# A change to a kernel

A Trainium2 kernel in Tile for eight cores. Each change is traced through the code before it is run; then its result is given, and at the end why.

## The inputs

From the reference program:

~~~python
D_MODEL = 2048
BATCH = 1
SEQ = 256
DEPTH = 1
GLA_HEADS = 4
GLA_DK = D_MODEL // (2 * GLA_HEADS)
GLA_DV = D_MODEL // GLA_HEADS
GLA_RANK = 16
GLA_TAU = 16.0
GLA_CHUNK = 64
FOX_HEADS = 8
FOX_DH = 128
FOX_BLOCK = 128
D_FF = 5632
CONV_W = 3
PLE_DIM = 256
LN_EPS = 1e-5
RMS_EPS = 1e-6
ALPHA = (2 * DEPTH) ** 0.25
BETA = (8 * DEPTH) ** -0.25
GLA_QK = GLA_HEADS * GLA_DK
GLA_V = GLA_HEADS * GLA_DV
FOX_W = FOX_HEADS * FOX_DH
SPLITS = (GLA_QK, GLA_QK, GLA_V, GLA_V, GLA_RANK,
          FOX_W, FOX_W, FOX_W, FOX_HEADS,
          D_MODEL, D_MODEL)
N_IN = sum(SPLITS)
kernel_name = "hybrid_gla_fox_gated_merge_deepnorm"
_drawn_inputs = setup_float32
def setup_float32(seed: int = 0) -> dict:
    key = jax.random.key(0)
    ks = jax.random.split(key, 24)
    f32 = jnp.float32
    def nrm(k, shape, scale):
        return jax.random.normal(k, shape, f32) * scale
    L = DEPTH
    return {
        "x": nrm(ks[0], (BATCH, SEQ, D_MODEL), 1.0),
        "p": nrm(ks[1], (DEPTH, BATCH, SEQ, PLE_DIM), 1.0),
        "w_in": nrm(ks[2], (L, D_MODEL, N_IN), D_MODEL ** -0.5),
        "w_gla_lr": nrm(ks[3], (L, GLA_RANK, GLA_QK), GLA_RANK ** -0.5),
        "b_gla_lr": nrm(ks[4], (L, GLA_QK), 0.1),
        "gla_norm_g": 1.0 + nrm(ks[5], (L, GLA_DV), 0.02),
        "b_forget": jax.random.uniform(ks[6], (L, FOX_HEADS), f32, 1.0, 5.0),
        "w_branch_gla": nrm(ks[7], (L, GLA_V, D_MODEL), GLA_V ** -0.5),
        "w_branch_fox": nrm(ks[8], (L, FOX_W, D_MODEL), FOX_W ** -0.5),
        "w_out": nrm(ks[9], (L, D_MODEL, D_MODEL), BETA * D_MODEL ** -0.5),
        "ln1_g": 1.0 + nrm(ks[10], (L, D_MODEL), 0.02),
        "ln1_b": nrm(ks[11], (L, D_MODEL), 0.02),
        "w_gate": nrm(ks[12], (L, D_MODEL, D_FF), D_MODEL ** -0.5),
        "w_up": nrm(ks[13], (L, D_MODEL, D_FF), D_MODEL ** -0.5),
        "conv_w": nrm(ks[14], (L, CONV_W, D_FF), CONV_W ** -0.5),
        "conv_b": nrm(ks[15], (L, D_FF), 0.02),
        "w_down": nrm(ks[16], (L, D_FF, D_MODEL), BETA * D_FF ** -0.5),
        "ln2_g": 1.0 + nrm(ks[17], (L, D_MODEL), 0.02),
        "ln2_b": nrm(ks[18], (L, D_MODEL), 0.02),
        "w_ple_gate": nrm(ks[19], (L, D_MODEL, D_MODEL), D_MODEL ** -0.5),
        "w_ple_proj": nrm(ks[20], (L, PLE_DIM, D_MODEL), BETA * PLE_DIM ** -0.5),
    }
def setup_float32(seed=0):
    import zlib
    import numpy as np
    out = dict(_drawn_inputs(seed))
    spreads = {}
    factors = {'w_gla_lr': 3.426,
     'b_gla_lr': 8.0,
     'gla_norm_g': 8.0,
     'ln1_g': 2.847,
     'ln1_b': 2.868,
     'conv_b': 8.0,
     'ln2_g': 2.95,
     'ln2_b': 2.962}
    for name, (base, spread) in spreads.items():
        noise = np.random.default_rng([zlib.crc32(name.encode()), seed]).standard_normal(out[name].shape)
        drawn = base * np.exp(spread * noise) if base else spread * noise
        out[name] = __import__('jax').numpy.asarray(drawn.astype(out[name].dtype))
    for name, factor in factors.items():
        out[name] = (out[name] * factor).astype(out[name].dtype)
    return out
def setup_inputs():
    return {k: jnp.asarray(v).astype(jnp.bfloat16) for k, v in setup_float32(0).items()}
~~~

## The kernel

This version passes the check below. Parts that the changes do not touch are left out, as marked.

~~~python
import numpy as np
from concourse import mybir, bass
BF = mybir.dt.bfloat16
F32 = mybir.dt.float32
ACTF = mybir.ActivationFunctionType
OP = mybir.AluOpType
ALPHA = 2.0 ** 0.25
ALL8 = ("core_a", "core_b", "hbm")
def input_shard_spec():
    last8 = (None, None, ALL8)
    vec8 = (None, ALL8)
    return {
        "w_gla_lr": (None, None, ("core_a", "core_b")),
        "b_gla_lr": (None, ("core_a", "core_b")),
        "gla_norm_g": (None, "hbm"),
        "w_branch_gla": last8,
        "w_branch_fox": last8,
        "w_out": last8,
        "ln1_g": vec8,
        "ln1_b": vec8,
        "w_gate": last8,
        "w_up": last8,
# ... lines 23 to 30 stand in the diff
def kernel(tc, ins, outs):
    nc = tc.nc
    PE, V, S, G, SP = nc.tensor, nc.vector, nc.scalar, nc.gpsimd, nc.sync
    groups = [list(range(8))]
    eye = np.eye(128, dtype=np.float32)
    tri = np.triu(np.ones((128, 128), np.float32))
    low = np.where(tri.T > 0, 0.0, -1e30).astype(np.float32)
    cst_np = np.concatenate([eye, tri, low], axis=1)
    pair_np = np.zeros((8, 8, 128), np.float32)
# ... lines 40 to 45 stand in the diff
    with tc.sbuf_pool(name="sb", bufs=1) as sb, tc.sbuf_pool(name="ar", bufs=1) as ar, \
            tc.psum_pool(name="ps", bufs=1) as pp, tc.manual_schedule():
# ... lines 48 to 54 stand in the diff
            base, size, used = regions[where]
            if new:
                used = 0
            n = int(np.prod(shape[1:])) * (2 if dt == BF else 4)
            n = (n + 31) // 32 * 32
            assert used + n <= size, (where, name, used, n, size)
            regions[where][2] = used + n
            return ar.tile(shape, dt, name=name, offset=base + used, tag=f"ar_{name}")
        def acc():
            return pp.tile([128, 512], F32, name="acc", tag="acc", bufs=4)
        def sm():
            return pp.tile([128, 512], F32, name="sm", tag="sm", bufs=2)
        def tpb():
            return pp.tile([128, 1024], BF, name="tpb", tag="tp", bufs=2)
        def xs(X):
            return slice(X * 128, (X + 1) * 128)
        H = range(2)
        SS8 = [T(f"SS8{X}", [8, 128], F32) for X in H]
        OF = [T(f"OF{X}", [128, 8, 128]) for X in H]
        OG = [T(f"OG{X}", [128, 8, 2, 128]) for X in H]
        MG = [T(f"MG{X}", [128, 8, 2, 128]) for X in H]
        XG = [T(f"XG{X}", [128, 8, 2, 128]) for X in H]
        X2G = XG
        LNS = [[T(f"LNS{n}{X}", [8, 256], F32) for X in H] for n in H]
# ... lines 79 to 82 left out
        with tc.collective(replica_groups=groups, shared_outs=shared, sems=30) as cc:
            sems = list(cc.sems)
            def send(dst, src, pat):
                s = sems.pop()
                inc = cc.remote_dma_broadcast_einops(dst, src, remote_sem=s, repeat=pat)
                cc.wait_inc(s, inc, acquire=[dst])
            S.preload_act_table_set("natural_log_exp_and_others")
            pid = SP.partition_id()
            vpid = V.partition_id()
            apid = S.partition_id()
            pair = pid >> 1
            sync = mybir.DependencyInfo(mybir.DependencyClass.Sync, mybir.DependencyReason.DATA)
            loads = []
            def load(dst, src, after=None, window=None):
                d = SP.dma_start(out=dst, in_=src)
                if after is not None:
                    tc.add_manual_dep(d.ins, after.ins.name, sync, reason="meter")
                elif window and len(loads) >= window:
                    tc.add_manual_dep(d.ins, loads[-window].ins.name, sync, reason="meter")
                loads.append(d)
                return d
            def kview(src):
                return src.rearrange("(j p) c -> p j c", p=128)
            def load_k(dst, src, parts=2, **kw):
                n = dst.shape[1] // parts
                for i in range(parts):
                    load(dst[:, i * n:(i + 1) * n], src[:, i * n:(i + 1) * n], **kw)
            cst = T("cst", [128, 384])
            G.dma_start(out=cst[:], in_=cst_d[:, :])
            xr = A("XR", "xr", [128, 2, 2048])
# ... lines 113 to 128 stand in the diff
            WGR = A("GR", "WGR", [128, 16, 256])
            WMA = A("MA", "WMA", [128, 16, 256])
# ... lines 131 to 151 stand in the diff
            ones = T("ones", [128, 128])
            V.memset(ones[:], 1.0)
            onesf = T("onesf", [128, 128], F32)
            V.memset(onesf[:], 1.0)
# ... lines 156 to 162 stand in the diff
            for t in H:
                V.memset(AT[t][:], 0.0)
            Uf = T("Uf", [128, 128], F32)
# ... lines 166 to 174 stand in the diff
            pT = T("pT", [128, 2, 256])
            xT = A("XT", "xT", [128, 16, 256])
            AX = T("AX", [128, 2, 256], F32)
            def x_transpose(X, h):
                t = tpb()
                for j in range(8):
                    c = (h * 8 + j) * 128
                    PE.transpose(t[:, j * 128:(j + 1) * 128], xr[:, X, c:c + 128], idb)
                V.tensor_copy(xT[:, h * 8:h * 8 + 8, xs(X)], t[:].rearrange("p (j t) -> p j t", j=8))
            def late_params():
                for nm, o in (("conv_w", crow[0:3, :]),):
                    S.dma_start(out=o, in_=ins[nm][0])
                S.dma_start(out=crow[3:4, :], in_=ins["conv_b"][:, :])
                S.dma_start(out=sel[:], in_=pair_d[:, bass.ds(apid * 128, 128)])
                S.dma_start(out=pr[:], in_=ins["p"][0, 0].rearrange("(t p) c -> p t c", p=128))
                S.dma_start(out=WPP[:], in_=ins["w_ple_proj"][0].rearrange("(j p) c -> p j c", p=128))
            def params_1():
                t = tpb()
                for h in H:
                    PE.transpose(t[:, h * 6:h * 6 + 6], prow[:, xs(h)], cst[0:6, 0:6])
                V.tensor_copy(PC[:], t[:, 0:12].rearrange("p (h c) -> p h c", h=2))
            def params_2():
                t = tpb()
                for j in range(5):
                    c = j * 128 if j < 4 else 576
                    PE.transpose(t[:, j * 4:j * 4 + 4], crow[:, c:c + 128], cst[0:4, 0:4])
                PE.transpose(t[64:128, 20:24], crow[:, 512:576], cst[0:4, 0:4])
                V.tensor_copy(CC[:, 0:5, :], t[:, 0:20].rearrange("p (h c) -> p h c", h=5))
                V.tensor_copy(CC[64:128, 5, :], t[64:128, 20:24])
                t = tpb()
                for h in H:
# ... lines 206 to 240 stand in the diff
                for d in H:
                    V.tensor_scalar(la[X][:, d, :], pu[:, xs(d)], PC[:, d, 0:1], -160.0, OP.add, OP.max)
                V.scalar_tensor_tensor(tb[X][:], la[X][:], -1.0, la[X][:], OP.mult, OP.min)
                S.activation(tb[X][:], tb[X][:], ACTF.Exp)
                S.activation(tb[X][:], tb[X][:], ACTF.Ln, bias=1.0)
                V.scalar_tensor_tensor(la[X][:], la[X][:], 0.0, tb[X][:], OP.min, OP.subtract)
                for d in H:
                    V.tensor_tensor_scan(B[:, d, xs(X)], onesf[:], la[X][:, d, :],
                                         0.0 if X == 0 else B[:, d, 127:128], OP.mult, OP.add)
                if X == 0:
                    V.tensor_scalar(BX[:, :, 0:1], B[:, :, 127:128], 1.0 / 16, None, OP.mult)
                    V.tensor_scalar(BX[:, :, 1:2], B[:, :, 127:128], -1.0 / 16, None, OP.mult)
            def decay_e(X):
                V.tensor_tensor(tb[X][:].rearrange("p d (g s) -> p (d g) s", s=16),
                                B[:, :, xs(X)].rearrange("p d (g s) -> p d g s", s=16),
                                B[:, :, xs(X)].rearrange("p d (g s) -> p d g s", s=16)[:, :, :, 7:8]
                                .to_broadcast([128, 2, 8, 16]), OP.subtract)
                S.activation(EQ[X][:], tb[X][:], ACTF.Exp, scale=1.0 / 16)
                for d in H:
# ... lines 260 to 276 stand in the diff
                V.tensor_scalar(nl[:], nl[:], -1.0, 0.0, OP.mult, OP.max)
                V.tensor_tensor(nl[:], nl[:], nt[:], OP.add)
                for X in H:
                    V.tensor_copy(NLb[:, X, :], nl[:, X:X + 1].to_broadcast([128, 128]))
            def proj(X, ws, name="acc"):
                p = acc()
                for i, (w, c) in enumerate(ws):
# ... lines 284 to 295 stand in the diff
                k = p[:, 256:512].rearrange("p (d t) -> p d t", d=2)
                V.scalar_tensor_tensor(QT[X][:], q, 1.0 / 16, EQ[X][:], OP.mult, OP.mult)
                S.copy(KS[X][:], k)
                if X == 1:
                    V.scalar_tensor_tensor(QX[:], q, 1.0 / 16, EX[1][:], OP.mult, OP.mult)
                else:
                    V.tensor_tensor(KX[:], k, EX[0][:], OP.mult)
                for d in H:
                    for h in H:
                        w = 64 * (h + 1)
                        o = KE[X][:, d, h * 4:h * 4 + 4, 0:w]
                        V.tensor_tensor(o, o, KS[X][:, d, 0:w].unsqueeze(1).to_broadcast([128, 4, w]), OP.mult)
            def fqk(X):
                p = proj(X, ((WF, 0), (WF, 1)))
                S.activation(FQ[:, X, :], p[:, 0:128], ACTF.Copy, scale=128.0 ** -0.5)
                S.copy(FK[:, X, :], p[:, 128:256])
            def sigmoid(out, src, tmp):
                V.tensor_scalar(tmp, src, -40.0, None, OP.max)
# ... lines 314 to 321 stand in the diff
                for c in H:
                    V.scalar_tensor_tensor(GS[X][:, c, :], p[:, xs(c)], PC[:, c, 1:2], GS[X][:, c, :], OP.mult, OP.mult)
            SG = [T(f"SG{X}", [128, 4, 128], F32) for X in H]
# ... lines 325 to 332 stand in the diff
            def fox_scores(X):
                w = 128 * (X + 1)
                ps = sm()
                PE.matmul(ps[:, 0:w], lhsT=FQ[:, X, :], rhs=FK[:].rearrange("p x t -> p (x t)")[:, 0:w], start=True, stop=False)
                PE.matmul(ps[:, 0:128], lhsT=NLb[:, 0, :], rhs=Uf[:], start=False, stop=False)
                if X == 1:
                    PE.matmul(ps[:, 128:256], lhsT=NLb[:, 0, :], rhs=onesf[:], start=False, stop=False)
                    PE.matmul(ps[:, 128:256], lhsT=NLb[:, 1, :], rhs=Uf[:], start=False, stop=False)
                PE.matmul(ps[:, X * 128:w], lhsT=idb, rhs=LOW, start=False, stop=True)
                V.tensor_reduce(mx[:, X:X + 1], ps[:, 0:w], mybir.AxisListType.X, OP.max, negate=True)
                S.activation(P[:, X, 0:w], ps[:, 0:w], ACTF.Exp, bias=mx[:, X:X + 1], accum_out=su[:, X:X + 1])
                V.reciprocal(su[:, X:X + 1], su[:, X:X + 1])
                V.tensor_scalar(P[:, X, 0:w], P[:, X, 0:w], su[:, X:X + 1], None, OP.mult)
            def fox_pt(X):
                t = tpb()
                for s in range(X + 1):
                    PE.transpose(t[:, xs(s)], P[:, X, xs(s)], idb)
                V.tensor_copy(PT[:, X:2 * X + 1, :], t[:, 0:128 * (X + 1)].rearrange("p (i t) -> p i t", i=X + 1))
            def fox_out(X):
                po = sm()
                for s in range(X + 1):
# ... lines 354 to 362 stand in the diff
                for g in range(8):
                    for d in H:
                        PE.matmul(pt[:, g * 16:g * 16 + 16], lhsT=KE[X][:, d, g, :],
                                  rhs=QT[X][:, d, g * 16:g * 16 + 16], start=(d == 0), stop=(d == 1))
                V.copy_predicated(AT[X][:], Ui[:], pt[:, 0:128])
                if X == 1:
                    px = sm()
                    for d in H:
                        PE.matmul(px[:, 0:128], lhsT=KX[:, d, :], rhs=QX[:, d, :], start=(d == 0), stop=(d == 1))
                    S.copy(AT[2][:], px[:, 0:128])
            def gla_o(X):
                pg = acc()
                for c in H:
                    if X == 1:
                        PE.matmul(pg[:, xs(c)], lhsT=VV[:, 0, xs(c)], rhs=AT[2][:], start=True, stop=False)
                    PE.matmul(pg[:, xs(c)], lhsT=VV[:, X, xs(c)], rhs=AT[X][:], start=(X == 0), stop=True)
                o = pg[:, 0:256].rearrange("p (c t) -> p c t", c=2)
                S.activation(sq[X][:], o, ACTF.Square)
                V.tensor_tensor(GO[X][:], o, GS[X][:], OP.mult)
            def gla_ss(X):
                pss = sm()
                for c in H:
                    PE.matmul(pss[0:1, 0:128], lhsT=ones[:, 0:1], rhs=sq[X][:, c, :], start=(c == 0), stop=(c == 1))
                V.tensor_copy(ssr[X][:], pss[0:1, 0:128])
                send(SS8[X][:], ssr[X][:], "R p f -> S (R p) f")
            def gla_norm(X):
                p8 = sm()
                PE.matmul(p8[:, 0:128], lhsT=sel[:], rhs=SS8[X][:], start=True, stop=True)
                S.activation(rs[X][:], p8[:, 0:128], ACTF.Ln, scale=1.0 / 512, bias=epsr[:, 0:1])
# ... lines 392 to 444 stand in the diff
            def branch(X):
                pf = acc()
                for c in H:
                    for r in range(8):
                        PE.matmul(pf[:, xs(c)], lhsT=WBF[:, r, xs(c)], rhs=OF[X][:, r, :], start=(r == 0), stop=(r == 7))
                V.tensor_tensor(t2[:], pf[:, 0:256].rearrange("p (c t) -> p c t", c=2), SG[X][:, 2:4, :], OP.mult)
                pg = acc()
                for c in H:
                    for k in range(16):
                        PE.matmul(pg[:, xs(c)], lhsT=WBG[:, k, xs(c)], rhs=OG[X][:, k // 2, k % 2, :],
                                  start=(k == 0), stop=(k == 15))
                V.tensor_tensor(t1[:], pg[:, 0:256].rearrange("p (c t) -> p c t", c=2), SG[X][:, 0:2, :], OP.mult)
                V.tensor_tensor(MS[:, X], t1[:], t2[:], OP.add)
                send(MG[X][:], MS[:, X], "R p c t -> S p R c t")
            Z = [A("MB", f"Z{X}", [128, 2, 128], F32, new=(X == 0)) for X in H]
            ZZ = [A("MB", f"ZZ{X}", [128, 2, 2, 128]) for X in H]
            X1 = [A("XT", f"X1{X}", [128, 2, 128]) for X in H]
            X2 = [T(f"X2{X}", [128, 2, 128]) for X in H]
            AXX = [A("MB", f"AXX{X}", [128, 2, 128], F32) for X in H]
            PPj = A("MB", "PPj", [128, 2, 256], F32)
            rows = [[A("XT", f"row{n}{X}", [1, 256], F32) for X in H] for n in H]
            def ln_z(X, psum, resid):
                V.tensor_tensor(Z[X][:], resid, psum[:, 0:256].rearrange("p (c t) -> p c t", c=2), OP.add)
                V.tensor_copy(ZZ[X][:, :, 0, :], Z[X][:])
                S.activation(ZZ[X][:, :, 1, :], Z[X][:], ACTF.Square)
            def ln_stats(n, X):
                st = sm()
                for c in H:
                    PE.matmul(st[0:1, 0:256], lhsT=ones[:, 0:1], rhs=ZZ[X][:, c].rearrange("p a t -> p (a t)"),
# ... lines 474 to 476 left out
            def ln_apply(n, X, out, dst):
                st = sm()
                PE.matmul(st[:, 0:256], lhsT=onesf[0:8, :], rhs=LNS[n][X][:], start=True, stop=True)
# ... lines 480 to 482 left out
                V.tensor_scalar(mu[:], st[:, 0:128], 1.0 / 2048, None, OP.mult)
                V.tensor_tensor(va[:], mu[:], mu[:], OP.mult)
                V.scalar_tensor_tensor(va[:], st[:, 128:256], 1.0 / 2048, va[:], OP.mult, OP.subtract)
                V.tensor_scalar(va[:], va[:], 0.0, None, OP.max)
                S.activation(va[:], va[:], ACTF.Ln, bias=epsr[:, 1:2])
                S.activation(va[:], va[:], ACTF.Exp, scale=-0.5)
                V.tensor_tensor(z[:], z[:], mu[:].unsqueeze(1).to_broadcast([128, 2, 128]), OP.subtract)
                V.tensor_tensor(z[:], z[:], va[:].unsqueeze(1).to_broadcast([128, 2, 128]), OP.mult)
                for c in H:
                    V.tensor_scalar(out[:, c, :], z[:, c, :], PC[:, c, 2 + 2 * n:3 + 2 * n], PC[:, c, 3 + 2 * n:4 + 2 * n],
                                    OP.mult, OP.add)
                send(dst[:], out[:], "R p c t -> S p R c t")
            po = [None, None]
            def out_mm(X, c):
                if c == 0:
                    po[X] = acc()
                for k in range(16):
                    PE.matmul(po[X][:, xs(c)], lhsT=WO[:, k, xs(c)], rhs=MG[X][:, k // 2, k % 2, :],
                              start=(k == 0), stop=(k == 15))
            def ple_proj():
                for X in H:
                    p = acc()
                    for j in H:
                        PE.matmul(p[:, 0:256], lhsT=pT[:, j, xs(X)], rhs=WPP[:, j, :], start=(j == 0), stop=(j == 1))
                    S.activation(PPj[:, X, :], p[:, 0:256], ACTF.Copy, scale=0.5)
            branch(0)
            branch(1)
            out_mm(0, 0)
            out_mm(0, 1)
            ln_z(0, po[0], AX[:, :, 0:128])
            out_mm(1, 0)
            ln_stats(0, 0)
            out_mm(1, 1)
            ln_z(1, po[1], AX[:, :, 128:256])
            ple_proj()
            ln_apply(0, 0, X1[0], XG[0])
            ln_stats(0, 1)
            GB = A("MA", "GB", [128, 6, 258], F32, new=True)
            V.memset(GB[:, :, 0:2], 0.0)
            def up_tile(X, col, i):
                p = acc()
                for k in range(16):
                    PE.matmul(p[:, 0:128], lhsT=WGA[i][:, k, col:col + 128], rhs=XG[X][:, k // 2, k % 2, :],
                              start=(k == 0), stop=(k == 15))
                return p
            def conv_h(X, j, ps, gp, up, h):
                c0 = 2 + X * 128
                S.copy(GB[ps, j, c0:c0 + 128], gp)
                y = T("y", [128, 128], F32, bufs=2)
                V.tensor_scalar(y[ps, :], GB[ps, j, c0 - 2:c0 + 126], CC[ps, j, 0:1], CC[ps, j, 3:4], OP.mult, OP.add)
# ... lines 533 to 547 stand in the diff
                u5 = A("GR", f"u5{X}", [128, 128], F32)
                u4 = A("GR", f"u4{X}", [128, 128], F32)
                S.copy(u5[hi, :], pu[lo, 0:128])
                S.copy(u4[lo, :], pu[hi, 0:128])
                S.copy(u4[hi, :], pm[lo, 0:128])
                h5 = T("h", [128, 128], BF, bufs=4)
                conv_h(X, 5, hi, pm[hi, 0:128], u5[hi, :], h5)
                send(HG[X][5][hi], h5[hi, :], "R p t -> S p R t")
                pg = up_tile(X, 256, 2)
                h4 = T("h", [128, 128], BF, bufs=4)
                conv_h(X, 4, full, pg[:, 0:128], u4[:], h4)
                send(HG[X][4], h4[:], "R p t -> S p R t")
            wd = ins["w_down"][0].rearrange("(r q) c -> q r c", q=704)
            WD = [A(n, f"WD{j}", [128, 8, 256], new=(w == 0))
# ... lines 562 to 574 stand in the diff
            for j in range(1, 4):
                up_full(0, j)
            up_rest(0)
            for X in H:
                V.tensor_scalar(AXX[X][:], X1[X][:], ALPHA, None, OP.mult)
            for j in range(4):
                up_full(1, j)
            up_rest(1)
            S.preload_act_table_set("natural_log_exp_and_others")
            def down(X, c, js):
                if c == 0 and js[0] == 0:
                    po[X] = acc()
                for j in js:
                    for r in range(8):
                        w, q = (WD[j], full) if j < 5 else (WDR, hi)
                        PE.matmul(po[X][:, xs(c)], lhsT=w[q, r, xs(c)], rhs=HG[X][j][q, r, :],
                                  start=(j == 0 and r == 0), stop=(j == 5 and r == 7))
            def ple(X):
                t = tpb()
                for c in H:
                    PE.transpose(t[:, xs(c)], X2[X][:, c, :], idb)
                xo = T("xo", [128, 256], F32, bufs=2)
                V.tensor_tensor(xo[:], t[:, 0:256], PPj[:, X, :], OP.add)
                p = acc()
                for k in range(16):
                    PE.matmul(p[:, 0:256], lhsT=X2G[X][:, k // 2, k % 2, :], rhs=WPL[:, k, :],
                              start=(k == 0), stop=(k == 15))
                sg = T("sg", [128, 256], F32, bufs=2)
                S.activation(sg[:], p[:, 0:256], ACTF.Tanh, scale=0.5)
                V.tensor_tensor(sg[:], sg[:], PPj[:, X, :], OP.mult)
                ov = T("ov", [128, 256], BF, bufs=2)
                V.tensor_tensor(ov[:], sg[:], xo[:], OP.add)
                og = OG[X][:].rearrange("p r c t -> p r (c t)")
                send(og, ov[:], "R p c -> S p R c")
                SP.dma_start(out=outs[0][0, xs(X), :], in_=OG[X][:].rearrange("p r c t -> p (r c t)"))
# ... lines 610 to 621 left out
            S.preload_act_table_set("exp_and_others")
            for X in H:
                ple(X)
~~~

## The check

Each version is built for the chip and then run in the instruction-level simulator with its race detector on. The run must end, and the outputs must be finite and agree with the reference within bounds. A version can fail by a data race, a semaphore race, a deadlock, NaN or inf, wrong values, a read of memory that it has not written, or a refusal by the build. The simulator fills memory that was never written with NaN and refuses most reads of bytes that still belong to an earlier tile. Tile gives a tile its slot at its first write; tiles of one tag take their slots in the order in which the code first writes them, while other ready work may be reordered; a deadlock over slots is found when the kernel is built. The race detector takes semaphore waits and drains, with what follows from them, as order. Queue order serves between TensorE's matmuls and transposes, except in the row-tile case below; on another engine it does not order a compute instruction's write after an earlier compute instruction's read, whatever the distance. It also counts as data races, when nothing orders them, two engines on one PSUM bank and 32-partition quadrant, reads included; two matmuls from different row tiles of one tiling mode into one bank and quadrant; and two Pool instructions in which different Q7 cores both read or both write the same 16 partitions, the cores being counted from each operand's start partition. A wait on an engine's compute instruction covers its earlier compute instructions. Most reads of SBUF or PSUM bytes last written under another tensor's name are refused, padding included.

## Change 1, to the kernel above

~~~diff
--- before.py
+++ after.py
@@ -23,8 +23,6 @@
         "conv_w": last8,
         "conv_b": vec8,
         "w_down": last8,
-        "ln2_g": vec8,
-        "ln2_b": vec8,
         "w_ple_gate": last8,
         "w_ple_proj": last8,
     }
@@ -40,6 +38,7 @@
     for k in range(8):
         for r in range(8):
             pair_np[k, r, :] = float(k // 2 == r // 2)
+    oh_d = nc.inline_tensor(np.eye(8, dtype=np.float32), "oh_np")
     cst_d = nc.inline_tensor(cst_np, "cst_np")
     pair_d = nc.inline_tensor(pair_np.reshape(8, 1024), "pair_np")
     w_in = ins["w_in"][0]
@@ -48,7 +47,7 @@
         def T(name, shape, dt=BF, bufs=None):
             return sb.tile(shape, dt, name=name, tag=name, bufs=bufs)
         regions = {}
-        for nm, b in (("VF", 13056), ("Q", 8192), ("K", 8192), ("F", 8192), ("GR", 8192), ("MA", 8192), ("MB", 8192),
+        for nm, b in (("VF", 12288), ("Q", 8192), ("K", 8192), ("F", 8192), ("GR", 8192), ("MA", 8192), ("MB", 8192),
                       ("XR", 8192), ("XT", 8192), ("G0", 16384), ("G1", 16384), ("G2", 12288)):
             regions[nm] = [sum(v[1] for v in regions.values()), b, 0]
         def A(where, name, shape, dt=BF, new=False):
@@ -113,16 +112,14 @@
             x_in = ins["x"][0]
             for h in H:
                 load(xr[:, 0, h * 1024:(h + 1) * 1024], x_in[0:128, h * 1024:(h + 1) * 1024])
-            WVF = A("VF", "WVF", [128, 16, 408])
-            for k in (0, 8):
-                ks = slice(k, k + 8)
-                load(WVF[:, ks, 0:256], kview(w_in[:, bass.ds(pid * 256 + 2048, 256)])[:, ks])
-                load(WVF[:, ks, 256:384], kview(w_in[:, bass.ds(pid * 128 + 8208, 128)])[:, ks])
-                load(WVF[:, ks, 384:400], kview(w_in[:, 6144:6160])[:, ks])
-                load(WVF[:, ks, 400:408], kview(w_in[:, 9232:9240])[:, ks])
-                if k == 0:
-                    for h in H:
-                        load(xr[:, 1, h * 1024:(h + 1) * 1024], x_in[128:256, h * 1024:(h + 1) * 1024])
+            WGF = T("WGF", [128, 16, 40])
+            V.memset(WGF[:, :, 16:32], 0.0)
+            load(WGF[:, :, 0:16], kview(w_in[:, 6144:6160]))
+            load(WGF[:, :, 32:40], kview(w_in[:, 9232:9240]))
+            for h in H:
+                load(xr[:, 1, h * 1024:(h + 1) * 1024], x_in[128:256, h * 1024:(h + 1) * 1024])
+            WV = A("VF", "WV", [128, 16, 256])
+            WFV = A("VF", "WFV", [128, 16, 128])
             WQ = A("Q", "WQ", [128, 16, 256])
             WK = A("K", "WK", [128, 16, 256])
             WF = A("F", "WF", [128, 16, 256])
@@ -131,21 +128,30 @@
             WMB = A("MB", "WMB", [128, 16, 256])
             load_k(WQ, kview(w_in[:, bass.ds(pair * 256, 256)]))
             load_k(WK, kview(w_in[:, bass.ds(pair * 256 + 1024, 256)]))
+            load_k(WV, kview(w_in[:, bass.ds(pid * 256 + 2048, 256)]))
             load_k(WF[:, :, 0:128], kview(w_in[:, bass.ds(pid * 128 + 6160, 128)]))
             load_k(WF[:, :, 128:256], kview(w_in[:, bass.ds(pid * 128 + 7184, 128)]))
+            load_k(WFV, kview(w_in[:, bass.ds(pid * 128 + 8208, 128)]))
             load_k(WGR, kview(w_in[:, bass.ds(pid * 256 + 4096, 256)]))
             load_k(WMA, kview(w_in[:, bass.ds(pid * 256 + 9240, 256)]))
             load_k(WMB, kview(w_in[:, bass.ds(pid * 256 + 11288, 256)]))
             WBF = T("WBF", [128, 8, 256])
-            load_k(WBF, kview(ins["w_branch_fox"][0]), 1)
-            WBG = A("XR", "WBG", [128, 16, 256], new=True)
+            load_k(WBF, kview(ins["w_branch_fox"][0]), 1, window=2)
+            gpid = G.partition_id()
             prow = T("prow", [6, 256])
             for i, nm in enumerate(["b_gla_lr", "gla_norm_g", "ln1_g", "ln1_b", "ln2_g", "ln2_b"]):
-                G.dma_start(out=prow[i:i + 1, :], in_=ins[nm][:, :])
-            bfr = T("bfr", [1, 8])
-            G.dma_start(out=bfr[:], in_=ins["b_forget"][:, :])
-            WLR = T("WLR", [16, 256])
-            G.dma_start(out=WLR[:], in_=ins["w_gla_lr"][0])
+                src = ins[nm][:, :] if i < 4 else ins[nm][:, bass.ds(gpid * 256, 256)]
+                G.dma_start(out=prow[i:i + 1, :], in_=src)
+                if i == 0:
+                    WLR = T("WLR", [16, 256])
+                    G.dma_start(out=WLR[:], in_=ins["w_gla_lr"][0])
+                    bfc = T("bfc", [40, 1], F32)
+                    G.dma_start(out=bfc[32:40, :], in_=ins["b_forget"].rearrange("o f -> f o"))
+                    oh = T("oh", [40, 1], F32)
+                    S.dma_start(out=oh[32:40, :], in_=oh_d[:, bass.ds(apid, 1)])
+            grow = T("grow", [32, 128])
+            G.dma_start(out=grow[0:16, :], in_=ins["ln2_g"][0].rearrange("(j p) -> j p", p=128))
+            G.dma_start(out=grow[16:32, :], in_=ins["ln2_b"][0].rearrange("(j p) -> j p", p=128))
             idb = cst[:, 0:128]
             U = cst[:, 128:256]
             LOW = cst[:, 256:384]
@@ -156,7 +162,7 @@
             epsr = T("epsr", [128, 2], F32)
             V.memset(epsr[:, 0:1], 1e-6)
             V.memset(epsr[:, 1:2], 1e-5)
-            KE = [A("G0", f"KE{t}", [128, 2, 8, 128]) for t in H]
+            KE = [A("G1", f"KE{t}", [128, 2, 8, 128]) for t in H]
             for t in H:
                 V.memset(KE[t][:, :, 0:4, 64:128], 0.0)
             AT = [T(f"AT{t}", [128, 128]) for t in range(3)]
@@ -166,9 +172,9 @@
             V.tensor_copy(Uf[:], U)
             Ui = T("Ui", [128, 128], mybir.dt.int32)
             V.tensor_copy(Ui[:], U)
-            crow = T("crow", [4, 704])
+            crow = A("G0", "crow", [4, 704])
             sel = T("sel", [8, 128], F32)
-            pr = T("pr", [128, 2, 256])
+            pr = A("G0", "pr", [128, 2, 256])
             WPP = T("WPP", [128, 2, 256])
             PC = T("PC", [128, 2, 6], F32)
             CC = T("CC", [128, 6, 4], F32)
@@ -206,35 +212,31 @@
                     for X in H:
                         PE.transpose(t[:, (h * 2 + X) * 128:(h * 2 + X + 1) * 128], pr[:, X, xs(h)], idb)
                 V.tensor_copy(pT[:], t[:, 0:512].rearrange("p (h t) -> p h t", h=2))
-            VV = A("G0", "VV", [128, 2, 256])
-            FV = A("G0", "FV", [128, 2, 128])
-            NLb = A("G0", "NLb", [128, 2, 128], F32)
-            GL = T("GL", [128, 2, 16])
-            FFs = T("FFs", [128, 2, 8], F32)
+            VV = A("G2", "VV", [128, 2, 256])
+            FV = A("G2", "FV", [128, 2, 128])
+            NLb = A("G2", "NLb", [128, 2, 128], F32)
+            FFT = T("FFT", [40, 256], F32)
             GLT = T("GLT", [16, 256])
-            pa = [None, None]
-            def a_mm(X, k0):
-                if k0 == 0:
-                    pa[X] = acc()
-                for k in range(k0, k0 + 8):
-                    PE.matmul(pa[X][:, 0:408], lhsT=xT[:, k, xs(X)], rhs=WVF[:, k, :], start=(k == 0), stop=False)
-                if k0 == 8:
-                    PE.matmul(pa[X][:, 400:408], lhsT=ones[0:1, :], rhs=bfr[:], start=False, stop=True)
-                    V.tensor_copy(GL[:, X, :], pa[X][:, 384:400])
-                    V.tensor_copy(FFs[:, X, :], pa[X][:, 400:408])
-                    S.copy(VV[:, X, :], pa[X][:, 0:256])
-                    S.copy(FV[:, X, :], pa[X][:, 256:384])
+            def low_rank():
+                p = sm()
+                for k in range(16):
+                    PE.matmul(p[0:40, 0:256], lhsT=WGF[:, k, :], rhs=xT[:, k, :], start=(k == 0), stop=(k == 15))
+                V.tensor_copy(GLT[:], p[0:16, 0:256])
+                V.tensor_scalar(FFT[32:40, :], p[32:40, 0:256], bfc[32:40, :], None, OP.add)
+            def values(w, n, out):
+                for X in H:
+                    p = acc()
+                    for k in range(16):
+                        PE.matmul(p[:, 0:n], lhsT=xT[:, k, xs(X)], rhs=w[:, k, :], start=(k == 0), stop=(k == 15))
+                    S.copy(out[:, X, :], p[:, 0:n])
             B = A("G1", "B", [128, 2, 256], F32)
-            EQ = [A("G1", f"EQ{X}", [128, 2, 128], F32) for X in H]
-            EX = [A("G1", f"EX{X}", [128, 2, 128], F32) for X in H]
-            la = [A("G1", f"la{X}", [128, 2, 128], F32) for X in H]
-            tb = [A("G1", f"tb{X}", [128, 2, 128], F32) for X in H]
+            la = [A("XR", f"la{X}", [128, 2, 128], F32, new=(X == 0)) for X in H]
+            tb = [A("XR", f"tb{X}", [128, 2, 128], F32) for X in H]
+            EQ = [A("XR", f"EQ{X}", [128, 2, 128], F32) for X in H]
+            EX = [A("XR", f"EX{X}", [128, 2, 128], F32) for X in H]
             BX = T("BX", [128, 2, 2], F32)
-            KD = [[A("G2", f"KD{d}{h}", [128, 4, 64 * (h + 1)], F32) for h in H] for d in H]
+            KD = [A("G1", f"KD{h}", [128, 4, 64 * (h + 1)], F32) for h in H]
             def decay_u(X):
-                t = tpb()
-                PE.transpose(t[0:16, 0:128], GL[:, X, :], idb)
-                V.tensor_copy(GLT[:, xs(X)], t[0:16, 0:128])
                 pu = sm()
                 for d in H:
                     PE.matmul(pu[:, xs(d)], lhsT=WLR[:, xs(d)], rhs=GLT[:, xs(X)], start=True, stop=True)
@@ -260,17 +262,20 @@
                     ref = B[:, d, xs(X)].rearrange("p (g s) -> p g s", s=16)[:, :, 7:8]
                     for h in H:
                         w = 64 * (h + 1)
-                        V.tensor_tensor(KD[d][h][:], ref[:, h * 4:h * 4 + 4].to_broadcast([128, 4, w]),
+                        V.tensor_tensor(KD[h][:], ref[:, h * 4:h * 4 + 4].to_broadcast([128, 4, w]),
                                         B[:, d, X * 128:X * 128 + w].unsqueeze(1).to_broadcast([128, 4, w]),
                                         OP.subtract)
-                        S.activation(KE[X][:, d, h * 4:h * 4 + 4, 0:w], KD[d][h][:], ACTF.Exp, scale=1.0 / 16)
+                        S.activation(KE[X][:, d, h * 4:h * 4 + 4, 0:w], KD[h][:], ACTF.Exp, scale=1.0 / 16)
                 for d in H:
                     S.activation(EX[X][:, d, :], B[:, d, xs(X)], ACTF.Exp, bias=BX[:, d, X:X + 1],
                                  scale=(2 * X - 1) / 16.0)
             nl = T("nl", [128, 2], F32)
             nt = T("nt", [128, 2], F32)
             def forget():
-                V.tensor_copy(nl[:].unsqueeze(2), FFs[:, :, bass.ds(vpid, 1)])
+                p = sm()
+                for X in H:
+                    PE.matmul(p[:, X:X + 1], lhsT=FFT[32:40, xs(X)], rhs=oh[32:40, :], start=True, stop=True)
+                V.tensor_copy(nl[:], p[:, 0:2])
                 V.scalar_tensor_tensor(nt[:], nl[:], -1.0, nl[:], OP.mult, OP.min)
                 S.activation(nt[:], nt[:], ACTF.Exp)
                 S.activation(nt[:], nt[:], ACTF.Ln, bias=1.0)
@@ -284,12 +289,12 @@
                     for k in range(16):
                         PE.matmul(p[:, xs(i)], lhsT=w[:, k, xs(c)], rhs=xT[:, k, xs(X)], start=(k == 0), stop=(k == 15))
                 return p
-            QT = [A("G2", f"QT{X}", [128, 2, 128]) for X in H]
-            QX = A("G2", "QX", [128, 2, 128])
-            KX = A("G2", "KX", [128, 2, 128])
-            KS = [A("G2", f"KS{X}", [128, 2, 128]) for X in H]
-            FQ = A("G1", "FQ", [128, 2, 128])
-            FK = A("G1", "FK", [128, 2, 128])
+            QT = [A("G1", f"QT{X}", [128, 2, 128]) for X in H]
+            QX = A("G1", "QX", [128, 2, 128])
+            KX = A("G1", "KX", [128, 2, 128])
+            KS = [A("G1", f"KS{X}", [128, 2, 128]) for X in H]
+            FQ = A("G2", "FQ", [128, 2, 128])
+            FK = A("G2", "FK", [128, 2, 128])
             def qk(X):
                 p = proj(X, ((WQ, 0), (WQ, 1), (WK, 0), (WK, 1)))
                 q = p[:, 0:256].rearrange("p (d t) -> p d t", d=2)
@@ -314,8 +319,8 @@
                 S.activation(tmp, tmp, ACTF.Exp, scale=-1.0)
                 S.activation(tmp, tmp, ACTF.Ln, bias=1.0)
                 S.activation(out, tmp, ACTF.Exp, scale=-1.0)
-            GS = [A("G0", f"GS{X}", [128, 2, 128], F32) for X in H]
-            GO = [A("G0", f"GO{X}", [128, 2, 128], F32) for X in H]
+            GS = [A("G2", f"GS{X}", [128, 2, 128], F32) for X in H]
+            GO = [A("G2", f"GO{X}", [128, 2, 128], F32) for X in H]
             def gate(X):
                 p = proj(X, ((WGR, 0), (WGR, 1)))
                 sigmoid(GS[X][:], p[:, 0:256].rearrange("p (c t) -> p c t", c=2), GO[X][:])
@@ -325,8 +330,8 @@
             def merge_gates(X):
                 p = proj(X, ((WMA, 0), (WMA, 1), (WMB, 0), (WMB, 1)))
                 sigmoid(SG[X][:], p[:].rearrange("p (c t) -> p c t", c=4), SG[X][:])
-            P = A("G1", "P", [128, 2, 256])
-            PT = A("G1", "PT", [128, 3, 128])
+            P = A("G2", "P", [128, 2, 256])
+            PT = A("G2", "PT", [128, 3, 128])
             mx = T("mx", [128, 2], F32)
             su = T("su", [128, 2], F32)
             FO = T("FO", [128, 2, 128])
@@ -354,9 +359,9 @@
                     PE.matmul(po[:, 0:128], lhsT=FV[:, s, :], rhs=PT[:, X + s, :], start=(s == 0), stop=(s == X))
                 V.tensor_copy(FO[:, X, :], po[:, 0:128])
                 send(OF[X][:], FO[:, X, :], "R p t -> S p R t")
-            sq = [A("G1", f"sq{X}", [128, 2, 128]) for X in H]
+            sq = [A("G2", f"sq{X}", [128, 2, 128]) for X in H]
             ssr = [T(f"ssr{X}", [1, 128], F32) for X in H]
-            rs = [A("G1", f"rs{X}", [128, 128], F32) for X in H]
+            rs = [A("G2", f"rs{X}", [128, 128], F32) for X in H]
             OGs = T("OGs", [128, 2, 2, 128])
             def gla_at(X):
                 pt = sm()
@@ -392,53 +397,52 @@
                 S.activation(rs[X][:], rs[X][:], ACTF.Exp, scale=-0.5)
                 V.tensor_tensor(OGs[:, X], GO[X][:], rs[X][:].unsqueeze(1).to_broadcast([128, 2, 128]), OP.mult)
                 send(OG[X][:], OGs[:, X], "R p c t -> S p R c t")
-            for h in H:
-                x_transpose(0, h)
+            for X in H:
+                for h in H:
+                    x_transpose(X, h)
+            params_1()
+            low_rank()
+            decay_u(0)
+            forget()
+            decay_u(1)
+            decay_e(0)
             late_params()
-            params_1()
-            a_mm(0, 0)
-            for h in H:
-                x_transpose(1, h)
-            a_mm(1, 0)
-            a_mm(0, 8)
-            decay_u(0)
-            a_mm(1, 8)
-            decay_u(1)
-            forget()
-            params_2()
-            decay_e(0)
-            V.tensor_scalar(AX[:], xT[:, bass.ds(vpid * 2, 2), :], ALPHA, None, OP.mult)
             qk(0)
             decay_e(1)
+            V.tensor_scalar(AX[:], xT[:, bass.ds(vpid * 2, 2), :], ALPHA, None, OP.mult)
             qk(1)
+            values(WV, 256, VV)
+            gla_at(0)
             fqk(0)
             fox_scores(0)
+            gla_at(1)
             fqk(1)
             fox_scores(1)
-            gla_at(0)
+            params_2()
+            values(WFV, 128, FV)
             fox_pt(0)
             gate(0)
             gla_o(0)
-            gla_at(1)
             fox_out(0)
             fox_pt(1)
             gate(1)
             gla_ss(0)
             gla_o(1)
             fox_out(1)
-            load_k(WBG, kview(ins["w_branch_gla"][0]))
+            WBG = A("XR", "WBG", [128, 16, 256], new=True)
+            load_k(WBG, kview(ins["w_branch_gla"][0]), window=2)
             WO = A("Q", "WO", [128, 16, 256], new=True)
-            load_k(WO, kview(ins["w_out"][0]))
+            load_k(WO, kview(ins["w_out"][0]), window=2)
+            WGA = [A(f"G{i}", f"WG{i}", [128, 16, 512 if i < 2 else 384], new=True) for i in range(3)]
+            for i in range(3):
+                n = 256 if i < 2 else 192
+                for g, nm in enumerate(("w_up", "w_gate")):
+                    load_k(WGA[i][:, :, g * n:(g + 1) * n], kview(ins[nm][0][:, i * 256:i * 256 + n]), window=2)
             merge_gates(0)
             gla_ss(1)
             gla_norm(0)
             merge_gates(1)
             gla_norm(1)
-            WGA = [A(f"G{i}", f"WG{i}", [128, 16, 512 if i < 2 else 384], new=True) for i in range(3)]
-            for i in range(3):
-                n = 256 if i < 2 else 192
-                for g, nm in enumerate(("w_up", "w_gate")):
-                    load_k(WGA[i][:, :, g * n:(g + 1) * n], kview(ins[nm][0][:, i * 256:i * 256 + n]), window=3)
             MS = A("XT", "MS", [128, 2, 2, 128], new=True)
             t1 = A("XT", "t1", [128, 2, 128], F32)
             t2 = A("XT", "t2", [128, 2, 128], F32)
@@ -533,15 +537,16 @@
                 V.scalar_tensor_tensor(y[ps, :], GB[ps, j, c0 - 1:c0 + 127], CC[ps, j, 1:2], y[ps, :], OP.mult, OP.add)
                 V.scalar_tensor_tensor(y[ps, :], GB[ps, j, c0:c0 + 128], CC[ps, j, 2:3], y[ps, :], OP.mult, OP.add)
                 S.activation(y[ps, :], y[ps, :], ACTF.Gelu_apprx_tanh)
-                V.tensor_tensor(h[ps, :], y[ps, :], up, OP.mult)
+                return V.tensor_tensor(h[ps, :], y[ps, :], up, OP.mult)
             full, lo, hi = slice(0, 128), slice(0, 64), slice(64, 128)
             def up_full(X, j):
                 i, o = divmod(j, 2)
                 pu = up_tile(X, o * 128, i)
                 pg = up_tile(X, 256 + o * 128, i)
                 h = T("h", [128, 128], BF, bufs=4)
-                conv_h(X, j, full, pg[:, 0:128], pu[:, 0:128], h)
+                last = conv_h(X, j, full, pg[:, 0:128], pu[:, 0:128], h)
                 send(HG[X][j], h[:], "R p t -> S p R t")
+                return last
             def up_rest(X):
                 pu = up_tile(X, 0, 2)
                 pm = up_tile(X, 128, 2)
@@ -562,13 +567,15 @@
                   for j, (n, w) in enumerate((("VF", 0), ("VF", 1), ("VF", 2), ("F", 0), ("F", 1)))]
             WDR = A("GR", "WDR", [128, 8, 256], new=True)
             WPL = A("K", "WPL", [128, 16, 256], new=True)
+            S.preload_act_table_set("gelu_apprx_tanh_and_others")
+            gate_ins = up_full(0, 0)
+            for i in H:
+                load(WPL[:, i * 8:i * 8 + 8], kview(ins["w_ple_gate"][0])[:, i * 8:i * 8 + 8],
+                     after=gate_ins if i == 0 else None, window=2)
             for j in range(5):
                 c = j * 128 if j < 4 else 576
-                load(WD[j][:], wd[c:c + 128], window=3)
-            load(WDR[hi], wd[512:576], window=3)
-            load_k(WPL, kview(ins["w_ple_gate"][0]), window=3)
-            S.preload_act_table_set("gelu_apprx_tanh_and_others")
-            up_full(0, 0)
+                load(WD[j][:], wd[c:c + 128], window=2)
+            load(WDR[hi], wd[512:576], window=2)
             S.preload_act_table_set("natural_log_exp_and_others")
             ln_apply(0, 1, X1[1], XG[1])
             S.preload_act_table_set("gelu_apprx_tanh_and_others")
~~~

### Trace

1. The hunks in order.
   - `ln2_g`, `ln2_b` leave the shard spec. `oh_d`, an 8x8 identity in DRAM, is added. Region VF shrinks to 12288.
   - WVF splits into WGF (T tile, 40 columns) and WV, WFV (region VF). `prow` rows 4 and 5 are sliced by `gpid`. New tiles are `bfc`, `oh`, `grow` and `FFT`.
   - KE moves to G1; `crow` and `pr` move to G0.
   - `a_mm` becomes `low_rank` and `values`. VV, FV, NLb move to G2; la, tb, EQ, EX move to XR; KD loses its `d` index.
   - `forget` becomes two fp32 matmuls. QT, QX, KX, KS go to G1. FQ, FK, GS, GO, P, PT, sq, rs go to G2.
   - The call order changes, and the WGA loads move in front of `merge_gates(0)`.
   - `conv_h` and `up_full` return an instruction. WPL loads after it, WD and WDR after that, with window 2.

2. Do the regions still fit?
   - VF: WV 8192 + WFV 4096 = 12288; WD0 to WD2 at 4096 each = 12288.
   - G1: KE 8192, B 2048, KD 1024 + 2048, QT 1024, QX 512, KX 512, KS 1024 = 16384, exactly the size.
   - G2: VV 1024, FV 512, NLb 1024, FQ and FK 1024, GS 2048, GO 2048, P 1024, PT 768, sq 1024, rs 1024 = 11520 of 12288.
   - XR: la, tb, EQ, EX at 2048 per pair = 8192. G0: 1408 + 1024.
   - T tiles gain 1280 + 32 + 32 + 256 + 1024 = 2624. They lose crow 1408, pr 1024 and bfr, GL, FFs at about 160; the regions lose 768. The total falls.

3. Are all bytes of WGF written before `low_rank`? Columns 0:16 and 32:40 come by DMA, and `V.memset(WGF[:, :, 16:32], 0.0)` covers the rest. Source 6144:6160 is the rank block (1024+1024+2048+2048 = 6144), and 9232:9240 is the forget block (6160+3072 = 9232). The output `p[0:40, 0:256]` is 1 KiB per partition in one bank, with one start and one stop over k = 0 to 15. VectorE then reads p[0:16] and p[32:40]; the second starts at 32, as do FFT and bfc. Closed.

4. Who fills `bfc` and `oh`? b_forget is bf16 and bfc is fp32, so the DMA casts; it is issued by `G.dma_start`, and the Trainium skill's DMA page ties casts to the GpSimd queue. `oh` is fp32 to fp32 from ScalarE's queue, 8 rows of column `apid`. Both destinations are rows 32:40, and only those are read.

5. `forget`: `lhsT=FFT[32:40, xs(X)], rhs=oh[32:40, :]`. K = 8, both operands start at partition 32, the output is 128 partitions x 1 column. Column X receives FFT row 32+pid over the tokens of X, the value that `FFs[:, :, vpid]` gave, with the bias now added by VectorE. The second `start=True` clears bits only and leaves column 0's data, as the Trainium skill's PSUM page says.
   Is there a row-tile conflict with `decay_u`, whose K = 16 sits at row tile 0? In `sm` order: low_rank slot 0, decay_u(0) slot 1, forget slot 0, decay_u(1) slot 1. The banks differ, and a reuse of a slot waits for VectorE's read. Both matmuls of `forget` share row tile 32. Closed.

6. `prow` rows 4 and 5 now read 256 columns at gpid*256 of an unsharded 2048. The same numbering is used by `pid * 256` and by `vpid * 2` in AX, so LN2 parameters match the core's columns. `grow` is written on 32 rows and no printed line reads it. That costs space and two DMAs.

7. XR reuse: la[0] is first written in `decay_u(0)`. All four `x_transpose` calls, the readers of xr, now stand before it. EX[1] and EQ[1] are last read in `qk(1)`; the WBG load comes after `fox_out(1)`. Closed.

8. G0 and G1 reuse: crow and pr are loaded in `late_params` after `decay_e(0)` and read in `params_2`, before WGA[0]. KE, QT, KX, QX are last read in `gla_at(1)`, B and KD in `decay_e(1)`, all before WGA[1]. KE's upper zeros come from the memset under the same name.

9. KD[h] is written by VectorE for d = 0, read by ScalarE, and written again for d = 1. It is one tile, so Tile records the write after read and adds the wait. The old code already reused it between X = 0 and X = 1.

10. G2 reuse is the doubtful one. The load of WGA[2] (16*384*2 = 12288, all of G2) is written before `merge_gates(0)`, `gla_ss(1)`, `gla_norm(0)` and `gla_norm(1)`. These still read sq[1] and GO[0], GO[1], and first write rs[0] and rs[1], all in G2. Does the load overwrite live bytes, or block for ever?
    - A slot comes at the first write, and WGA[2] needs the release of sq[1] and GO[1], which follows their last accessors. So the DMA cannot land on them early.
    - Can rs come too late? GO[1] was written in `gate(1)` and is last read in `V.tensor_tensor(OGs[:, X], GO[X][:], rs[X]...)` of `gla_norm(1)`, the same instruction that last reads rs[1]. G2 is never wholly free before that, so rs[0] and rs[1] take their bytes first.
    - Does anything before that point need SP? The waiting load is on SP. `gla_ss` and `gla_norm` use TensorE, VectorE, ScalarE and the sends of SS8 and OG. The engine that issues `cc.remote_dma_broadcast_einops` is not printed. If it were SP, the send of SS8[1] would stand behind the load and close a cycle.
    - The tags differ (`ar_WG2`, `ar_rs0`), so the rule of order within a tag does not hold rs behind WGA[2]; other ready work may go ahead. How strictly `tc.manual_schedule()` holds order across engines is also not printed.
    On the stated rules the load waits and the rest runs on. A strict order across engines would be a deadlock at the build.

11. PSUM slots in the new order: `values` takes an `acc` per X and ScalarE empties it. `gla_at(1)` takes two `sm`, and each earlier one has its reader issued already. No slot needs a later reader. FV is written before `fox_out(0)`, VV before `gla_o(0)`, and the AT memsets precede `gla_at`.

12. `after=gate_ins`: `up_full(0, 0)` needs WGA[0] and XG[0], both written ahead of the WPL load in code order, so the added Sync edge makes no cycle. WPL goes to K, whose WK was last read in `qk(1)`. WDR is created before `up_rest` takes u5 and u4 behind it in GR: 4096 + 4*512 fits. WD goes to VF and F, whose weights were last read in `values` and `fqk`. Window 2 names earlier loads only.

13. Weighing: operands, values, space and first writes all close. The one open place is step 10, a build deadlock that needs strict order across engines or sends on SP. The riskiest access, the WGA[2] load over sq, GO and rs, is held by the final `tensor_tensor` of `gla_norm(1)`, which keeps GO[1] alive past every rs access. The forecast is a pass, with deadlock as the main alternative.

Verdict before the run: it passes the check (chance of passing: 66 in 100).

### Result

The version deadlocked.

~~~text
concourse.bass_interp.DeadlockException: Deadlock detected!
Tile WG2_879 (needed by I-888, InstDMACopy from kernel.py::96) is waiting for a slot of tag 'ar_WG2' of pool 'ar' (bufs=1); live tiles on the bytes of that tag's free slots: GO0_254, GO1_255.
If tiles on the same bytes must be live at the same time, give one of them other bytes, for example with offset= or a larger ring window.
Core 0, ins I-889, InstDMACopy from kernel.py::96 deadlocked waiting for instruction I-888, InstDMACopy from kernel.py::96 to start in instruction I-889
Core 0, ins I-890, InstDMACopy from kernel.py::96 deadlocked waiting for instruction I-888, InstDMACopy from kernel.py::96 to complete in instruction I-890
Core 0, ins I-969, InstActivation from kernel.py::396 deadlocked waiting for instruction I-888, InstDMACopy from kernel.py::96 to start in instruction I-969
Core 0, ins I-970, InstActivation from kernel.py::397 deadlocked waiting for instruction I-969, InstActivation from kernel.py::396 to complete in instruction I-970
Core 0, ins I-971, InstTensorTensor from kernel.py::398 deadlocked waiting for instruction I-970, InstActivation from kernel.py::397 to complete in instruction I-971
Core 0, ins I-972, InstRemoteDMABroadcastHostgenTriggerAnt from kernel.py::86 deadlocked waiting for instruction I-971, InstTensorTensor from kernel.py::398 to complete in instruction I-972
Core 0, ins I-973, InstRemoteWaitInc from kernel.py::87 deadlocked waiting for instruction I-972, Inst
~~~

## Why change 1 failed

Another version passed the same check. Against the failing version:

~~~diff
--- before.py
+++ after.py
@@ -433,16 +433,20 @@
             load_k(WBG, kview(ins["w_branch_gla"][0]), window=2)
             WO = A("Q", "WO", [128, 16, 256], new=True)
             load_k(WO, kview(ins["w_out"][0]), window=2)
-            WGA = [A(f"G{i}", f"WG{i}", [128, 16, 512 if i < 2 else 384], new=True) for i in range(3)]
-            for i in range(3):
+            WGA = []
+            def load_gu(i):
                 n = 256 if i < 2 else 192
+                WGA.append(A(f"G{i}", f"WG{i}", [128, 16, 2 * n], new=True))
                 for g, nm in enumerate(("w_up", "w_gate")):
                     load_k(WGA[i][:, :, g * n:(g + 1) * n], kview(ins[nm][0][:, i * 256:i * 256 + n]), window=2)
+            load_gu(0)
+            load_gu(1)
             merge_gates(0)
             gla_ss(1)
             gla_norm(0)
             merge_gates(1)
             gla_norm(1)
+            load_gu(2)
             MS = A("XT", "MS", [128, 2, 2, 128], new=True)
             t1 = A("XT", "t1", [128, 2, 128], F32)
             t2 = A("XT", "t2", [128, 2, 128], F32)
~~~

Change 1 moves `GO` and `rs` into G2 and places the load of `WGA[2]`, which covers all 12288 bytes of G2, ahead of `gla_ss(1)`, `gla_norm(0)` and `gla_norm(1)`. The message says that `WG2_879` waits for bytes on which `GO0_254` and `GO1_255` are live. Their last printed reads are `V.tensor_tensor(OGs[:, X], GO[X][:], rs[X]...)` in the two `gla_norm` calls, written after the load.

The load I-888 therefore needs those reads to finish. The message shows the other half: the activation I-969 waits for I-888 "to start", I-970 waits for I-969, and the `InstTensorTensor` I-971 waits for I-970. That closes the cycle. I-969 to I-971 match the Ln, Exp and product of `gla_norm`. Since `GO0_254` is still live, the product of `gla_norm(0)` has not run, so I-969 is that call's Ln and the first write of `rs[0]`, whose bytes lie inside WG2's. The message shows that this write waits for I-888 to start but does not name the rule; that a later-written tile on overlapping bytes does not pass the waiting one is read from that wait.

The repair's `load_gu(2)` after `gla_norm(1)` puts the last `GO` and `rs` accesses in front of the load. `load_gu(0)` and `load_gu(1)` stay early, since no `gla_norm` operand lies in G0 or G1. It cures the order.

On a chip. The build stops while the instructions are being ordered, so no program exists and nothing reaches a chip.

The trace in hindsight. Step 10 went wrong. It found the exact load and tiles, then closed with "The tags differ (`ar_WG2`, `ar_rs0`), so the rule of order within a tag does not hold rs behind WGA[2]", and "rs[0] and rs[1] take their bytes first". That assumed that tags with different names but the same bytes are unordered. `A` passes `offset=base + used`, so both tags share G2's bytes, and `new=True` sets `used` back to 0; a first write in code order puts WG2 before rs. The kernel before the change was a clue: it loaded `WGA` after `gla_norm(1)`. Comparing that place with the new one would have shown that the last readers of `GO` had fallen behind the load.

The step's worry about sends on SP was not the cause: the only send listed, I-972, waits for I-971, downstream of the cycle, and the list has no send between I-890 and I-969, where that of SS8[1] belongs. Step 13 inherits the error by calling the late `GO` read a protection, when it is half of the cycle. Its claim, also made in step 10, that a deadlock needs strict order across engines or sends on SP is false too: the instructions written between I-890 and I-969 are not listed as blocked, and the wait of `rs[0]` for WG2's bytes was enough.

To carry over. When a change moves a whole-region load up or moves tiles into its region, list each old tile on those bytes and check that its last read, and any first write still to come, is written before the load. Distinct tag names at overlapping offsets should not be assumed free to pass each other.
